# A change to a kernel

A Trainium2 kernel in raw Bass. Each change is traced through the code before it is run; then its result is given, and at the end why.

## The inputs

From the reference program:

~~~python
D_MODEL = 1024
BATCH = 1
SEQ = 1024
DEPTH = 1
DEC_BATCH = 8
DEC_SEQ = 8
PAST_LEN = 1024
PAGE_SIZE = 128
H_M = 4
DH_M = D_MODEL // 2 // H_M
W_M = H_M * DH_M
H_S = 8
DH_S = D_MODEL // 2 // H_S
W_S = H_S * DH_S
N_IN = 4 * W_M + 2 * H_M + 3 * W_S
MLSTM_CHUNK = 64
SB_QBLOCK = 128
SB_BIAS_INIT = -7.0
GATE_SOFTCAP = 15.0
PEER_HEADS = 8
PEER_NKEYS = 128
PEER_NEXPERTS = PEER_NKEYS * PEER_NKEYS
PEER_DKEY = 256
PEER_TOPK = 16
PEER_BLOCK = 128
EPS = 1e-6
kernel_name = 'hymba_mlstm_stickbreak_peer_step'
~~~

The reference program's inputs, by name, type and shape:

~~~text
x_prompt: float32 [1, 1024, 1024]
x_sample: float32 [8, 8, 1024]
cache_sb_k: float32 [1, 80, 128, 8, 64]
cache_sb_v: float32 [1, 80, 128, 8, 64]
state_mlstm_C: float32 [1, 8, 4, 128, 128]
state_mlstm_n: float32 [1, 8, 4, 128]
state_mlstm_m: float32 [1, 8, 4]
page_table: int32 [8, 8]
c_prompt: float32 [1, 1024]
c_sample: float32 [8, 1024]
w_ada: float32 [1, 1024, 6144]
b_ada: float32 [1, 6144]
norm_mix_g: float32 [1, 1024]
norm_ffn_g: float32 [1, 1024]
w_in: float32 [1, 1024, 3592]
b_gates: float32 [1, 8]
qnorm_g: float32 [1, 8, 64]
knorm_g: float32 [1, 8, 64]
sb_bias: float32 [1, 8]
mlstm_head_g: float32 [1, 4, 128]
w_out: float32 [1, 1024, 1024]
w_query: float32 [1, 1024, 2048]
sub_keys_a: float32 [1, 128, 128]
sub_keys_b: float32 [1, 128, 128]
expert_u: float32 [1, 16384, 1024]
expert_v: float32 [1, 16384, 1024]
~~~

## The kernel

This version passes the check below. Parts that the changes do not touch are left out, as marked.

~~~python
from contextlib import ExitStack
import numpy as np
import concourse.bass as bass
from concourse import mybir
ALU = mybir.AluOpType
ACT = mybir.ActivationFunctionType
AX = mybir.AxisListType
F32 = mybir.dt.float32
BF16 = mybir.dt.bfloat16
I32 = mybir.dt.int32
U32 = mybir.dt.uint32
ds = bass.ds
P = 128
D = 1024
KD = D // P
SEQ = 1024
NT = SEQ // P
NB = 8
SQ = 8
NS = NB * SQ
PAST = 1024
PAGE = 128
NPG = PAST // PAGE
HM, DM = 4, 128
HS, DS = 8, 64
WM, WS = HM * DM, HS * DS
NIN = 4 * WM + 2 * HM + 3 * WS
TT = SEQ + NS
# ... lines 29 to 33 left out
KX = PH * TK
HT = 32
D0, D1 = 4, 8
TD = (D1 - D0) * P
# ... lines 38 to 46 left out
EXP_LN = "natural_log_exp_and_others"
class Signal:
    def __init__(self, sem, per=1, ahead=0):
        self.sem, self.per, self.ahead = sem, per, ahead
    def at(self, k, n=None):
        return k * self.per + ((self.per if n is None else n) + self.ahead * self.per)
    def ago(self, k, n=None):
        return k * self.per + (self.per if n is None else n)
def build(nc, io):
    ctx = ExitStack()
    with ctx:
        scopes = [(ctx, [])]
        def sem(name):
            scope, held = scopes[-1]
            held.append(scope.enter_context(nc.semaphore(name)))
            return held[-1]
        def pool_dma_sem(name):
            return ctx.enter_context(nc.semaphore(name))
        def phase(run, **kw):
            with ExitStack() as scope:
                scopes.append((scope, []))
                run(**kw)
                _, held = scopes.pop()
                with nc.Block() as block:
                    @block.sync
                    def _(sp):
                        for s in held:
                            sp.sem_clear(s)
        def signal(name, per=1, ahead=0):
# ... lines 76 to 78 left out
        def reached(eng, sig, value):
            s = sig.sem if isinstance(sig, Signal) else sig
            eng.wait_ge(s, value)
            if not isinstance(value, int):
                eng.sem_inc(passed[id(eng)], 1)
        def prime(eng, *sigs):
            for s in sigs:
                eng.sem_inc(s.sem, s.ahead * s.per)
        def dram(name, shape, dt=F32):
            return nc.dram_tensor(name, shape, dt, kind="Internal").ap()
        mod_d = dram("mod_d", (1 + NB, 6 * D))
        mix_d = dram("mix_d", ((NT + 1) * P, 4 * WM))
        sq_d = dram("sq_d", ((NT + 1) * P, WS))
        x1_d = dram("x1_d", ((NT + 1) * P, D))
        shared = dict(nc=nc, pool_dma_sem=pool_dma_sem, io=io, sem=sem, signal=signal, reached=reached, prime=prime,
                      mod_d=mod_d, mix_d=mix_d, sq_d=sq_d, x1_d=x1_d)
        outer = ExitStack()
        with outer:
            def sbo(name, shape, dt=F32):
                return outer.enter_context(nc.sbuf_tensor(name, shape, dt))
# ... lines 99 to 110 stand in the diff
                 nc.sbuf_tensor("w_out_sb", [P, KD, D], F32) as w_out:
                shared.update(cols=cols, bm_rows=bm_rows, carry_all=carry_all, w_out=w_out)
                phase(gates, **shared)
                phase(prompt_mix, **shared)
                with nc.sbuf_tensor("hcat_s", [P, D], F32) as hcat_s, \
                     nc.sbuf_tensor("past_K", [P, 2, NPG, WS], F32) as Kp, \
                     nc.sbuf_tensor("past_V", [P, 2, NPG, WS], F32) as Vp, \
                     nc.sbuf_tensor("past_rows", [P, NB * NPG], I32) as rows:
                    shared.update(hcat_s=hcat_s, Kp=Kp, Vp=Vp, rows=rows, past_v_in=pool_dma_sem("past_v_in"),
                                  past_k_in=[pool_dma_sem(f"past_k_in{n}") for n in range(4)])
                    phase(sample_mlstm, **shared)
                    phase(sample_attention, **shared)
        G_d = dram("G_d", (TD // HT, P, NK, HT))
        hf_d = dram("hf_d", (hf_at(NT) + NS, D))
        sc_d = dram("sc_d", (len(GATHER_TILES) - 1, P, 2 * PH, NK))
        with nc.sbuf_tensor("XT", [P, KD, TD], F32) as XT,              nc.sbuf_tensor("ids", [P, 2, KX], I32) as ids,              nc.sbuf_tensor("pick_gates", [P, 2, KX], F32) as pick_gates:
# ... lines 127 to 245 stand in the diff
        sq_g, sk_g, hm_g = sb("sq_g", [P, WS]), sb("sk_g", [P, WS]), sb("hm_g", [P, WM])
        b_gate = sb("b_gate", [P, 2 * HM])
        square = sb("square", [P, 2, 512])
        og = sb("og", [P, 512])
        ssq, ssh = sb("ssq", [P, 1]), sb("ssh", [P, 2, HS])
        rstd, rsh = sb("rstd", [P, 1]), sb("rsh", [P, 2, HS])
        gt = sb("gt", [P, 4, 2 * HM])
# ... lines 253 to 262 stand in the diff
        proj = signal("proj", 8, 1)
        read_act, read_dve = signal("read_act", 4, 1), signal("read_dve", 3, 1)
        gate_a, gate_v, gate_t, gate_c = signal("gate_a", 2), signal("gate_v", 3), signal("gate_t"), signal("gate_c")
        head_a, head_v = signal("head_a", 4), signal("head_v", 2)
        og_v, og_a = signal("og_v"), signal("og_a")
# ... lines 268 to 299 stand in the diff
                for n, (sig, rise) in enumerate([(staged_dve, 1), (staged_dve, 2), (read_act, 1), (read_act, 2),
# ... lines 301 to 326 stand in the diff
                bank_free = [(read_act, read_act.ago(k, 3)), (read_act, read_act.ago(k, 4)),
                             (read_dve, read_dve.ago(k, 3)), (read_act, read_act.ago(k, 2)),
# ... lines 329 to 334 stand in the diff
                    if n == 0:
                        reached(pe, gate_v, gate_v.at(k, 3))
# ... lines 337 to 349 stand in the diff
                act.activation(rstd[:, :], ssq[:, :], ACT.Ln, scale=1.0 / D, bias=EPS)
                act.drain()
                act.activation(rstd[:, :], rstd[:, :], ACT.Exp, scale=-0.5).then_inc(rstd_done.sem, 1)
            def head_norm(k, w):
                reached(act, proj, proj.at(k, 2 + w))
                act.activation(square[:, w, :], ps_p[w][:, :], ACT.Square).then_inc(head_a.sem, 1)
                reached(act, head_v, head_v.at(k, w + 1))
                act.activation(rsh[:, w, :], ssh[:, w, :], ACT.Ln, scale=1.0 / DS, bias=EPS)
                act.drain()
# ... lines 359 to 366 stand in the diff
                act.activation(gt[:, 1, :], gt[:, 2, :], ACT.Exp, scale=-1.0)
                act.drain()
# ... lines 369 to 401 stand in the diff
                reached(dve, head_a, head_a.at(k, 2 * w + 1))
                dve.tensor_reduce(ssh[:, w, :], square[:, w, :].rearrange("p (h d) -> p h d", h=HS), AX.X, ALU.add).then_inc(head_v.sem, 1)
                reached(dve, head_a, head_a.at(k, 2 * w + 2))
                v = stage[:, w, :].rearrange("p (h d) -> p h d", h=HS)
                dve.tensor_tensor(v, ps_p[w][:, :].rearrange("p (h d) -> p h d", h=HS),
                                  rsh[:, w, :].unsqueeze(2).broadcast_to([P, HS, DS]), ALU.mult).then_inc(read_dve.sem, 1)
                dve.drain()
# ... lines 409 to 416 stand in the diff
                dve.tensor_scalar(gt[:, 0, :], gt[:, 0, :], -30.0 * CAP, 30.0 * CAP, ALU.max, ALU.min).then_inc(gate_v.sem, 1)
                reached(dve, gate_a, gate_a.at(k, 1))
                dve.tensor_scalar(gt[:, 2, :], gt[:, 1, :], 1.0, None, ALU.add)
                dve.drain()
                dve.reciprocal(gt[:, 2, :], gt[:, 2, :])
                dve.drain()
                dve.tensor_scalar(gt[:, 2, :], gt[:, 2, :], -2.0 * CAP, CAP, ALU.mult, ALU.add).then_inc(gate_v.sem, 1)
                reached(dve, gate_a, gate_a.at(k, 2))
# ... lines 425 to 427 left out
                dve.drain()
                dve.sem_inc(gate_v.sem, 1)
                reached(dve, stored, stored.ago(k))
# ... lines 431 to 441 stand in the diff
                dve.sem_inc(read_dve.sem, 1)
                reached(dve, og_a, og_a.at(k))
                dve.tensor_scalar(og[:, :], og[:, :], 1.0, None, ALU.add)
                dve.drain()
                dve.reciprocal(og[:, :], og[:, :])
                dve.drain()
# ... lines 448 to 455 stand in the diff
        sb = lambda n, s, d=F32: ctx.enter_context(nc.sbuf_tensor(n, s, d))
        ps = lambda n, s, d=F32: ctx.enter_context(nc.psum_tensor(n, s, d))
        go_on = sb("go_on", [HM, TT])
# ... lines 459 to 463 left out
        ps_k = [ps(f"ps_k{i}", [P, 4, P]) for i in range(3)]
        ps_y = ps("ps_y", [P, HM, NCH])
# ... lines 466 to 468 left out
        sample = lambda a: a[:, SEQ:TT].rearrange("p (c t) -> p c t", t=SQ)
        block = ctx.enter_context(nc.Block())
        @block.sync
        def _(sp):
            sp.dma_start(m_start[:, :], io["state_mlstm_m"].rearrange("a b h -> h (a b)"), allow_slow_non_contiguous=True).then_inc(m_in, 16)
            sp.wait_ge(stepped, 1)
            sp.dma_start(io["m_prompt"].rearrange("a b h -> h (a b)"), m_row[:, SEQ - 1:SEQ], allow_slow_non_contiguous=True).then_inc(m_out, 16)
            sp.dma_start(io["m_sample"].rearrange("a b h -> h (a b)"), sample(m_row)[:, :, SQ - 1], allow_slow_non_contiguous=True).then_inc(m_out, 16)
            sp.wait_ge(m_out, 32)
        @block.gpsimd
        def _(pool):
            pool.memset(sel_head[:, :, :], 0.0).then_inc(sel_made, 1)
            pool.wait_ge(sel_made, 1)
            pool.affine_select(out=sel_head[:, :, :], in_=sel_head[:, :, :], compare_op=ALU.not_equal, fill=1.0, base=0,
                               pattern=[[-1, HM], [0, P]], channel_multiplier=1).then_inc(sel_made, 1)
        @block.vector
        def _(dve):
            i_row, f_row = gate_rows[:, 0, :], gate_rows[:, 1, :]
# ... lines 487 to 515 left out
            for view, c0, c1, t in ((prompt, 0, NT, P), (sample, NT, NCH, SQ)):
                wide = lambda a: a[:, c0:c1].unsqueeze(2).broadcast_to([HM, c1 - c0, t])
# ... lines 518 to 520 left out
            dve.sem_inc(stepped, 1)
# ... lines 522 to 527 left out
        def _(act):
            act.preload_act_table_set(EXP_LN)
            act.wait_ge(stepped, 2)
            act.activation(kinds[32:32 + HM, :], kinds[32:32 + HM, :], ACT.Exp)
            act.activation(kinds[64:64 + HM, :], m_row[:, :], ACT.Exp, scale=-1.0)
            act.activation(kinds[96:96 + HM, :], kinds[96:96 + HM, :], ACT.Exp)
            act.activation(carry[:, :], carry[:, :], ACT.Exp)
            act.drain()
            act.sem_inc(exped, 1)
        @block.tensor
        def _(pe):
            pe.wait_ge(exped, 1)
            pe.wait_ge(sel_made, 2)
            for n in range(NT + 1):
                w = P if n < NT else NS
                pe.transpose(ps_k[n // 4][0:w, n % 4, :], kinds[:, n * P:n * P + w], ident[:, :])
            for h in range(HM):
                t = pe.matmul(ps_y[:, h, :], sel_head[:, h, :], carry[:, :], start=True, stop=True)
            t.then_inc(turned, 1)
def prompt_mix(nc, io, sem, mod_d, mix_d, sq_d, x1_d, ident, cols, bm_rows, carry_all, sel_head, w_out, **_):
    V1 = DM + 1
    SLOTS = NT * HS
    with ExitStack() as ctx:
        sb = lambda n, s, d=F32: ctx.enter_context(nc.sbuf_tensor(n, s, d))
        ps = lambda n, s, d=F32: ctx.enter_context(nc.psum_tensor(n, s, d))
# ... lines 553 to 556 left out
        after = sb("after", [P, P])
# ... lines 558 to 587 left out
        c_turned, c_ready, state_stored = sem("C_turned"), sem("C_ready"), sem("state_stored")
        block = ctx.enter_context(nc.Block())
        flat = lambda a: a.rearrange("a b t h d -> (a b t) (h d)")
        key_bufs = (lz[:, 0, :], lz[:, 1, :], zb[:, 0, :], zb[:, 1, :])
        width = lambda g: (g // HS + 1) * P
        by_act = lambda g: min(width(g) // P, 4)
        @block.sync
        def _(sp):
# ... lines 596 to 598 left out
            def load_sq(k):
                if k >= 1:
                    sp.wait_ge(t_sq, k)
                sp.dma_start(sq[:, :], sq_d[k * P:(k + 1) * P, :]).then_inc(sq_in, 16)
            def load(k):
                if k >= 1:
                    sp.wait_ge(mix_free, k)
                    sp.wait_ge(up_out, k)
                sp.dma_start(mx[:, :, :], mix_d[k * P:(k + 1) * P, :].rearrange("p (j n) -> p j n", j=4)).then_inc(mix_in, 16)
                sp.dma_start(v1[:, :, 0:DM], mix_d[k * P:(k + 1) * P, 2 * WM:3 * WM].rearrange("p (h n) -> p h n", h=HM)).then_inc(mix_in, 16)
            def load_x(k):
                if k >= 1:
                    sp.wait_ge(x1_stored, 16 * k)
                sp.dma_start(xr[:, :], io["x_prompt"][0, k * P:(k + 1) * P, :]).then_inc(xr_in, 16)
            def store(k):
                sp.wait_ge(x1_done, k + 1)
                sp.dma_start(x1_d[k * P:(k + 1) * P, :], xr[:, :]).then_inc(x1_stored, 16)
            load_sq(0)
            sp.dma_start(sb_bias[:, :], io["sb_bias"].broadcast_to([P, HS])).then_inc(bias_in, 16)
# ... lines 618 to 622 left out
            load_rows(sp, gate_a[:, :], mod_d, 2 * D, False).then_inc(gate_in, 16)
# ... lines 624 to 639 left out
        def _(pool):
            pool.memset(hide[:, :], 0.0)
            pool.memset(after[:, :], 0.0)
            pool.memset(ident_h[:, :], 0.0)
            pool.drain()
            pool.affine_select(out=hide[:, :], in_=hide[:, :], compare_op=ALU.is_gt, fill=HIDE, base=0,
                               pattern=[[-1, P]], channel_multiplier=1)
            pool.affine_select(out=after[:, :], in_=after[:, :], compare_op=ALU.is_ge, fill=HIDE, base=0,
                               pattern=[[1, P]], channel_multiplier=-1)
            pool.affine_select(out=ident_h[:, :], in_=ident_h[:, :], compare_op=ALU.not_equal, fill=1.0, base=0,
                               pattern=[[-1, P]], channel_multiplier=1)
            pool.drain()
            pool.sem_inc(masks, 1)
        @block.tensor
        def _(pe):
            banks = (psZ[:, 0:512], psZ[:, 512:1024], psA[:, 0:512], psA[:, 512:1024])
            n = 0
            for half in range(2):
                pe.wait_ge(k_in[half], 32)
                for pair in range(HS // 2):
# ... lines 660 to 665 left out
                    ins.then_inc(k_turned, 1)
# ... lines 667 to 765 left out
            for g in range(SLOTS + HS):
# ... lines 767 to 779 left out
                if g == SLOTS - 2:
                    for h in range(HM):
                        t = pe.transpose(psE[:, h * P:(h + 1) * P], Cn[:, h, 0:DM], ident[:, :])
                    t.then_inc(c_turned, 1)
        @block.scalar
        def _(act):
            act.preload_act_table_set(EXP_LN)
            def keep_queries(k):
                act.wait_ge(t_sq, k + 1)
                act.activation(QT[:, k % 2, :, :], psE[:, :].rearrange("p (h t) -> p h t", h=HM), ACT.Copy).then_inc(c_sq, 1)
            def softplus(g):
# ... lines 791 to 800 left out
                act.activation(l, l, ACT.Ln, bias=1.0).then_inc(l_done, 1)
            def weights(g):
                a = A[:, g % 2, 0:width(g)]
                act.wait_ge(d_done, g + 1)
                act.activation(a, a, ACT.Exp).then_inc(a_done, 1)
            def keep_turned(g):
# ... lines 807 to 810 left out
                act.activation(AT[:, g % 2, 0:n, :], psA[:, 0:n * P].rearrange("p (j t) -> p j t", t=P), ACT.Copy).then_inc(at_act, 1)
            def norm(k):
# ... lines 813 to 818 left out
                act.activation(ssq[:, :], ssq[:, :], ACT.Exp, scale=-0.5).then_inc(rs_done, 1)
            keep_queries(0)
            for g in range(SLOTS + HS):
                k, s = divmod(g, HS)
                if k < NT and s == 1:
                    act.wait_ge(t_qk, k + 1)
                    act.activation(qkT[:, 0:HM, :], psC[:, 0:512].rearrange("p (h t) -> p h t", h=HM), ACT.Copy).then_inc(c_qk_a, 1)
# ... lines 826 to 962 left out
    at = bass.IndirectOffsetOnAxis(rows[:, g * 2 * NPG + n:g * 2 * NPG + n + 1], 0)
# ... lines 964 to 967 left out
        sb = lambda n, s, d=F32: ctx.enter_context(nc.sbuf_tensor(n, s, d))
        ps = lambda n, s, d=F32: ctx.enter_context(nc.psum_tensor(n, s, d))
# ... lines 970 to 978 left out
        own = sb("s_own", [P, NB, NS])
# ... lines 980 to 993 left out
        here = slice(SEQ, SEQ + NS)
        block = ctx.enter_context(nc.Block())
        @block.sync
        def _(sp):
            sp.dma_start(table[:, :], io["page_table"].rearrange("b j -> (b j)").unsqueeze(0).broadcast_to([P, NB * NPG])).then_inc(table_in, 16)
            sp.dma_start(mx[:, :, :], mix_d[here, :].rearrange("p (j n) -> p j n", j=4)).then_inc(loaded, 16)
            sp.dma_start(n_in[:, :], io["state_mlstm_n"].rearrange("a b h k -> (a b h) k")).then_inc(loaded, 16)
            sp.dma_start(C[:, :, :], io["state_mlstm_C"].rearrange("a b h v k -> v (a b h) k")).then_inc(loaded, 16)
            sp.wait_ge(ones_set, 1)
            sp.dma_start(v1[:, :, 0:DM], mix_d[here, 2 * WM:3 * WM].rearrange("p (h n) -> p h n", h=HM)).then_inc(loaded, 16)
            sp.wait_ge(up_c, NB)
            sp.dma_start(io["C_sample"].rearrange("a b h v k -> v (a b h) k"), C[:, :, :]).then_inc(kept, 16)
            sp.wait_ge(act_d, 6)
            sp.dma_start(io["n_sample"].rearrange("a b h k -> (a b h) k"), n_rows[:, :]).then_inc(kept, 16)
            sp.wait_ge(kept, 32)
# ... lines 1009 to 1176 left out
        sb = lambda n, s, d=F32: ctx.enter_context(nc.sbuf_tensor(n, s, d))
        ps = lambda n, s, d=F32: ctx.enter_context(nc.psum_tensor(n, s, d))
# ... lines 1179 to 1186 left out
        own16, own = sb("a_own16", [P, 2, HS]), sb("a_own", [P, HS])
# ... lines 1188 to 1191 left out
        bias = sb("a_bias", [P, 1])
# ... lines 1193 to 1203 left out
        block = ctx.enter_context(nc.Block())
        flat = lambda a: a.rearrange("a b t h d -> (a b t) (h d)")
        @block.sync
        def _(sp):
            sp.dma_start(qn[:, :], sq_d[SEQ:SEQ + NS, :]).then_inc(own_in, 16)
            sp.dma_start(kn[:, :], flat(io["k_sample"])).then_inc(own_in, 16)
            for b in range(2):
                sp.dma_start(bias[b * 64:(b + 1) * 64, :], io["sb_bias"].rearrange("a h -> h a")
                             .broadcast_to([HS, SQ]), allow_slow_non_contiguous=True).then_inc(bias_in, 16)
            for g in range(G):
                if g >= 1:
                    sp.wait_ge(o_out, g)
                sp.dma_start(Vn[:, :, :], flat(io["v_sample"])[g * 16:(g + 1) * 16, :].rearrange("(b q) n -> q b n", q=SQ)).then_inc(vn_in, 16)
                if g == 0:
                    load_rows(sp, gate_a[:, :], mod_d, 2 * D, True).then_inc(fin_in, 16)
                    sp.dma_start(xr[:, :], io["x_sample"].rearrange("b q d -> (b q) d")).then_inc(fin_in, 16)
            sp.wait_ge(x1_done, 1)
            sp.dma_start(x1_d[SEQ:SEQ + NS, :], xr[:, :]).then_inc(x1_kept, 16)
            sp.wait_ge(x1_kept, 16)
# ... lines 1223 to 1458 left out
        sb = lambda n, s, d=F32, new=sb: new(f"{name}_{n}", s, d)
# ... lines 1460 to 1529 left out
    rows = lambda k: P if k < NT else NS
# ... lines 1531 to 1544 left out
        sb = lambda n, s, d=F32: ctx.enter_context(nc.sbuf_tensor(n, s, d))
        ps = lambda n, s, d=F32: ctx.enter_context(nc.psum_tensor(n, s, d))
        ident = sb("r_ident", [P, P])
# ... lines 1548 to 1550 left out
        gain, shift = sb("r_gain", [P, D]), sb("r_shift", [P, D])
# ... lines 1552 to 1557 left out
        ssq, rstd = sb("r_ssq", [P, 1]), sb("r_rstd", [P, 1])
# ... lines 1559 to 1562 left out
        mods_in, sub_in, set_up, sub_t, sub_c = sem("r_mods_in"), sem("sub_in"), sem("r_setup"), sem("sub_t"), sem("sub_c")
        x_in, x_free, wq_in = [sem(f"r_x_in{i}") for i in range(2)], sem("r_x_free"), [sem(f"wq_in{i}") for i in range(2)]
# ... lines 1565 to 1570 left out
        block = ctx.enter_context(nc.Block())
        turned = lambda k, js: XT[:, js, (k - D0) * P:(k - D0 + 1) * P] if is_dense(k) else hT_g[:, js, 0:rows(k)]
        scores = lambda k: sc[:, (k - D0) % 2] if is_dense(k) else sg
        before = lambda k: max(asked.index(m) for m in GS if asked.index(m) < asked.index(k))
# ... lines 1575 to 1580 left out
            def load(i):
                k = asked[i]
                if i >= 2:
                    sp.wait_ge(x_free, i - 1)
                if k == NT:
                    sp.wait_ge(x_free, i)
                    load_rows(sp, gain[0:NS, :], mod_d, 4 * D, True).then_inc(mods_in, 16)
                    load_rows(sp, shift[0:NS, :], mod_d, 3 * D, True).then_inc(mods_in, 16)
                sp.dma_start(xp[0:rows(k), i % 2, :], x1_d[k * P:k * P + rows(k), :]).then_inc(x_in[i % 2], 16)
# ... lines 1590 to 1631 left out
        def _(pool):
            pool.iota(number_i[:, :], [[1, NK]], base=0, channel_multiplier=0)
            pool.iota(c.far_i[:, :], [[1, NC]], base=0, channel_multiplier=0)
            pool.memset(ident[:, :], 0.0)
            pool.drain()
            pool.affine_select(out=ident[:, :], in_=ident[:, :], compare_op=ALU.not_equal, fill=1.0, base=0,
                               pattern=[[-1, P]], channel_multiplier=1)
            pool.drain()
            pool.sem_inc(set_up, 1)
# ... lines 1641 to 1859 left out
        sb = lambda n, s, d=F32: ctx.enter_context(nc.sbuf_tensor(n, s, d))
        ps = lambda n, s, d=F32: ctx.enter_context(nc.psum_tensor(n, s, d))
        ident = sb("e_ident", [P, P])
# ... lines 1863 to 1886 left out
        block = ctx.enter_context(nc.Block())
# ... lines 1888 to 2187 left out
def kernel(**inputs):
# ... lines 2189 to 2191 left out
    arrays, io = {}, {}
    for name in _INS:
        a = np.ascontiguousarray(inputs[name])
        arrays[f"in_{name}"] = a
        io[name] = nc.dram_tensor(f"in_{name}", a.shape, mybir.dt.from_np(a.dtype), kind="ExternalInput").ap()
    for name, shape in _OUTS:
        io[name] = nc.dram_tensor(f"out_{name}", shape, F32, kind="ExternalOutput").ap()
# ... lines 2199 to 2201 left out
~~~

## The check

Each version is built for the chip and then run in the instruction-level simulator with its race detector on. The run must end, and the outputs must be finite and agree with the reference within bounds. A version can fail by a data race, a semaphore race, a deadlock, NaN or inf, wrong values, a read of memory that it has not written, or a refusal by the build. The simulator fills memory that was never written with NaN and refuses most reads of bytes that still belong to an earlier tile. The race detector takes semaphore waits and drains, with what follows from them, as order. Queue order serves between TensorE's matmuls and transposes, except in the row-tile case below; on another engine it does not order a compute instruction's write after an earlier compute instruction's read, whatever the distance. It also counts as data races, when nothing orders them, two engines on one PSUM bank and 32-partition quadrant, reads included; two matmuls from different row tiles of one tiling mode into one bank and quadrant; and two Pool instructions in which different Q7 cores both read or both write the same 16 partitions, the cores being counted from each operand's start partition. A wait on an engine's compute instruction covers its earlier compute instructions. Most reads of SBUF or PSUM bytes last written under another tensor's name are refused, padding included.

## Change 1, to the kernel above

~~~diff
--- before.py
+++ after.py
@@ -99,12 +99,8 @@
             ident = sbo("ident", [P, P])
             gate_rows = sbo("gate_rows", [HM, 2, TT])
             sel_head = sbo("sel_head", [HM, HM, P])
-            w_in_loaded = sem("w_in_loaded")
-            shared.update(sel_head=sel_head, ident=ident, gate_rows=gate_rows, w_in_loaded=w_in_loaded)
-            with nc.sbuf_tensor("w_in_sb", [P, KD, NIN], F32) as w_in_sb:
-                shared.update(w_in_sb=w_in_sb)
-                phase(modulation, **shared)
-                phase(projection, **shared)
+            shared.update(sel_head=sel_head, ident=ident, gate_rows=gate_rows)
+            phase(projection, **shared)
             with nc.sbuf_tensor("cols", [P, NT + 1, P], F32) as cols, \
                  nc.sbuf_tensor("bm_rows", [HM, TT], F32) as bm_rows, \
                  nc.sbuf_tensor("carry_all", [P, HM, NT + NB], F32) as carry_all, \
@@ -127,119 +123,25 @@
             shared.update(XT=XT, G_d=G_d, hf_d=hf_d, sc_d=sc_d, ids=ids, pick_gates=pick_gates)
             phase(routing, **shared)
             phase(apply, **shared)
-def modulation(nc, io, sem, pool_dma_sem, signal, reached, prime, mod_d, ident, w_in_sb, w_in_loaded, **_):
-    NC_, CH = 6 * D // 512, 512
-    NBUF = 3
-    with ExitStack() as ctx:
-        sb = lambda n, s, d=F32: ctx.enter_context(nc.sbuf_tensor(n, s, d))
-        ps = lambda n, s, d=F32: ctx.enter_context(nc.psum_tensor(n, s, d))
-        R = 1 + NB
-        c_rows = sb("c_rows", [R, D])
-        e_rows = sb("e_rows", [R, D])
-        silu_c = sb("silu_c", [R, D])
-        c_cols = sb("c_cols", [P, KD, R])
-        w_ada = sb("w_ada", [P, NBUF, KD, CH])
-        b_rows = sb("b_rows", [R, 2, CH])
-        g_rows = sb("g_rows", [R, 2, CH])
-        mod_rows = sb("mod_rows", [R, 2, CH])
-        ps_c = ps("ps_c", [P, KD, 16])
-        ps_m = ps("ps_m", [P, 2, CH])
-        c_in, w_in = sem("c_in"), [sem(f"w_ada_in{i}") for i in range(NBUF)]
-        b_in = [pool_dma_sem(f"b_ada_in{i}") for i in range(2)]
-        ident_done, silu_step, c_turned, c_copied = sem("ident_done"), sem("silu_step"), sem("c_turned"), sem("c_copied")
-        mod_summed, mod_added, mod_stored = sem("mod_summed"), sem("mod_added"), [pool_dma_sem(f"mod_stored{i}") for i in range(2)]
-        gains = {2: io["norm_mix_g"], 3: io["norm_mix_g"], 8: io["norm_ffn_g"], 9: io["norm_ffn_g"]}
-        block = ctx.enter_context(nc.Block())
-        @block.sync
-        def _(sp):
-            sp.dma_start(c_rows[0:1, :], io["c_prompt"]).then_inc(c_in, 16)
-            sp.dma_start(c_rows[1:R, :], io["c_sample"]).then_inc(c_in, 16)
-            for n in range(NC_):
-                if n >= NBUF:
-                    sp.wait_ge(mod_summed, n - NBUF + 1)
-                sp.dma_start(w_ada[:, n % NBUF], io["w_ada"][0, :, n * CH:(n + 1) * CH]
-                             .rearrange("(k p) n -> p k n", p=P)).then_inc(w_in[n % NBUF], 16)
-            sp.dma_start(w_in_sb[:, :, :], io["w_in"][0].rearrange("(k p) n -> p k n", p=P)).then_inc(w_in_loaded, 16)
-        def store_mod(eng, n):
-            eng.wait_ge(mod_added, n + 1)
-            eng.dma_start(mod_d[:, n * CH:(n + 1) * CH], mod_rows[:, n % 2, :]).then_inc(mod_stored[n % 2], 16)
-        @block.gpsimd
-        def _(pool):
-            pool.memset(ident[:, :], 0.0).then_inc(ident_done, 1)
-            pool.wait_ge(ident_done, 1)
-            pool.affine_select(out=ident[:, :], in_=ident[:, :], compare_op=ALU.not_equal, fill=1.0, base=0,
-                               pattern=[[-1, P]], channel_multiplier=1).then_inc(ident_done, 1)
-            for n in range(NC_):
-                if n >= 2:
-                    pool.wait_ge(mod_added, n - 1)
-                bias = io["b_ada"][0:1, n * CH:(n + 1) * CH].broadcast_to([R, CH])
-                pool.dma_start(b_rows[:, n % 2, :], bias).then_inc(b_in[n % 2], 16)
-                if n in gains:
-                    c0 = (n % 2) * CH
-                    pool.dma_start(g_rows[:, n % 2, :], gains[n][0:1, c0:c0 + CH].broadcast_to([R, CH])).then_inc(b_in[n % 2], 16)
-                if n >= 1:
-                    store_mod(pool, n - 1)
-            store_mod(pool, NC_ - 1)
-            pool.wait_ge(mod_stored[0], 16 * NC_ // 2)
-            pool.wait_ge(mod_stored[1], 16 * NC_ // 2)
-        @block.scalar
-        def _(act):
-            act.preload_act_table_set(EXP_LN)
-            act.wait_ge(silu_step, 1)
-            act.activation(e_rows[:, :], silu_c[:, :], ACT.Exp, scale=-1.0).then_inc(silu_step, 1)
-        @block.vector
-        def _(dve):
-            dve.wait_ge(c_in, 32)
-            dve.tensor_scalar(silu_c[:, :], c_rows[:, :], -80.0, None, ALU.max).then_inc(silu_step, 1)
-            dve.wait_ge(silu_step, 2)
-            dve.tensor_scalar(e_rows[:, :], e_rows[:, :], 1.0, None, ALU.add)
-            dve.drain()
-            dve.reciprocal(e_rows[:, :], e_rows[:, :])
-            dve.drain()
-            dve.tensor_tensor(silu_c[:, :], c_rows[:, :], e_rows[:, :], ALU.mult).then_inc(silu_step, 1)
-            dve.wait_ge(c_turned, 1)
-            dve.tensor_copy(c_cols[:, :, :], ps_c[:, :, 0:R]).then_inc(c_copied, 1)
-            rows_in = [0, 0]
-            for n in range(NC_):
-                rows_in[n % 2] += 16 + 16 * (n in gains)
-                dve.wait_ge(b_in[n % 2], rows_in[n % 2])
-                dve.wait_ge(mod_summed, n + 1)
-                if n >= 2:
-                    dve.wait_ge(mod_stored[n % 2], 16 * (n // 2))
-                out = mod_rows[:, n % 2, :]
-                ins = dve.tensor_tensor(out, ps_m[0:R, n % 2, :], b_rows[:, n % 2, :], ALU.add)
-                if n in gains:
-                    dve.drain()
-                    ins = dve.scalar_tensor_tensor(out=out, in0=out, scalar=1.0, in1=g_rows[:, n % 2, :],
-                                                   op0=ALU.add, op1=ALU.mult)
-                ins.then_inc(mod_added, 1)
-        @block.tensor
-        def _(pe):
-            pe.wait_ge(ident_done, 2)
-            pe.wait_ge(silu_step, 3)
-            for k in range(KD):
-                t = pe.transpose(ps_c[:, k, 0:R], silu_c[:, k * P:(k + 1) * P], ident[0:R, 0:R])
-            t.then_inc(c_turned, 1)
-            pe.wait_ge(c_copied, 1)
-            for n in range(NC_):
-                pe.wait_ge(w_in[n % NBUF], 16 * (n // NBUF + 1))
-                if n >= 2:
-                    pe.wait_ge(mod_added, n - 1)
-                for k in range(KD):
-                    m = pe.matmul(ps_m[0:R, n % 2, :], c_cols[:, k, :], w_ada[:, n % NBUF, k, :], start=k == 0, stop=k == KD - 1)
-                m.then_inc(mod_summed, 1)
 def load_rows(eng, dst, mod_d, col, sample):
     if sample:
         src = mod_d[1:1 + NB, col:col + D].unsqueeze(1).broadcast_to([NB, SQ, D])
     else:
         src = mod_d[0:1, col:col + D].broadcast_to([P, D])
     return eng.dma_start(dst, src)
-def projection(nc, io, sem, signal, reached, prime, mod_d, mix_d, sq_d, ident, w_in_sb, w_in_loaded, gate_rows, **_):
+def projection(nc, io, sem, pool_dma_sem, signal, reached, prime, mod_d, mix_d, sq_d, ident, gate_rows, **_):
+    CH, NBUF, R = 256, 4, 1 + NB
+    NC_, NCOL = 6 * D // CH, 2 * D // CH
     with ExitStack() as ctx:
         sb = lambda n, s, d=F32: ctx.enter_context(nc.sbuf_tensor(n, s, d))
         ps = lambda n, s, d=F32: ctx.enter_context(nc.psum_tensor(n, s, d))
+        w_in_sb = sb("w_in_sb", [P, KD, NIN])
+        w_ada = sb("w_ada", [P, NBUF, KD, CH])
+        b_rows, g_rows, mod_rows = sb("b_rows", [R, CH]), sb("g_rows", [R, CH]), sb("mod_rows", [R, CH])
+        bg_rows, bg = sb("bg_rows", [3 * KD, P]), sb("bg_cols", [P, 3 * KD])
+        c_cols = sb("c_cols", [P, KD, R])
+        shift, gain = sb("shift", [P, KD, R]), sb("gain", [P, KD, R])
         x = sb("x", [P, D])
-        gain, shift = sb("gain", [P, D]), sb("shift", [P, D])
         h = sb("h", [P, D])
         hT = sb("hT", [P, 2, KD, P])
         stage = sb("stage", [P, 7, 512])
@@ -253,10 +155,22 @@
         ps_t = ps("ps_t", [P, KD, P])
         ps_p = [ps(f"ps_p{i}", [P, 512]) for i in range(4)]
         ps_g = ps("ps_g", [P, 512])
-        ps_r = ps("ps_r", [HM, 2, P])
+        ps_m = ps("ps_m", [P, 512])
+        ps_r = ps_g[0:HM, 256:512].rearrange("p (r t) -> p r t", r=2)
+        ps_c = ps_t[:, 0, :].rearrange("p (k r) -> p k r", r=16)
+        ps_bg = ps_t[:, KD // 2, 0:3 * KD]
+        ps_col = ps_m[:, 0:2 * KD * 16].rearrange("p (j r) -> p j r", r=16)
+        rows_of = lambda n: stage[0:R, 2 * n:2 * n + 2, :].rearrange("p a b -> p (a b)")
+        c_rows, e_rows, silu_c = rows_of(0), rows_of(1), rows_of(2)
         S0 = 4 * WM + 2 * HM
         starts = [S0, S0 + WS, S0 + 2 * WS, 0, WM, 2 * WM, 3 * WM]
-        consts_in, mods_in = sem("consts_in"), sem("mods_in")
+        pieces = [(4 * WM, 2 * HM)] + [(c0, 512) for c0 in starts]
+        gains = range(4 * D // CH, 5 * D // CH)
+        c_in, bg_in, w_ada_in, w_in_in = sem("c_in"), sem("bg_in"), [sem(f"w_ada_in{i}") for i in range(NBUF)], [sem(f"w_in_in{i}") for i in range(len(pieces))]
+        w_more_in, b_in, mod_stored = [pool_dma_sem(f"w_ada_more{i}") for i in range(NBUF)], pool_dma_sem("b_ada_in"), pool_dma_sem("mod_stored")
+        ident_done, silu_step, c_turned, c_copied = sem("ident_done"), sem("silu_step"), sem("c_turned"), sem("c_copied")
+        mod_summed, cols_made, mod_added = sem("mod_summed"), sem("cols_made"), sem("mod_added")
+        consts_in = sem("consts_in")
         x_in, x_free = signal("x_in", 16), signal("x_free", 1, 1)
         ssq_done, rstd_done, h_done = signal("ssq_done"), signal("rstd_done"), signal("h_done")
         h_turned, hT_act, hT_dve = signal("h_turned"), signal("hT_act"), signal("hT_dve")
@@ -268,32 +182,27 @@
         staged_dve = signal("staged_dve", 3)
         stored = signal("stored", 16 * 7, 1)
         block = ctx.enter_context(nc.Block())
-        def tiles(eng, tile):
-            with eng.Fori(0, NT // 2) as pair:
-                tile(pair * 2, 0)
-                tile(pair * 2 + 1, 1)
-            tile(NT, 0, more=False)
+        ada = lambda n: io["w_ada"][0, :, n * CH:(n + 1) * CH].rearrange("(k p) n -> p k n", p=P)
         @block.sync
         def _(sp):
             prime(sp, stored)
-            for dst, src, w in ((sq_g, "qnorm_g", WS), (sk_g, "knorm_g", WS), (hm_g, "mlstm_head_g", WM)):
-                sp.dma_start(dst[:, :], io[src].rearrange("a h d -> a (h d)").broadcast_to([P, w])).then_inc(consts_in, 16)
-            sp.dma_start(b_gate[:, :], io["b_gates"].broadcast_to([P, 2 * HM])).then_inc(consts_in, 16)
-            load_rows(sp, gain[:, :], mod_d, D, False).then_inc(mods_in, 16)
-            load_rows(sp, shift[:, :], mod_d, 0, False).then_inc(mods_in, 16)
-            def load(k, sample):
+            sp.dma_start(c_rows[0:1, :], io["c_prompt"]).then_inc(c_in, 16)
+            sp.dma_start(c_rows[1:R, :], io["c_sample"]).then_inc(c_in, 16)
+            for n in range(NBUF):
+                sp.dma_start(w_ada[:, n], ada(n)).then_inc(w_ada_in[n], 16)
+            sp.dma_start(bg_rows[0:2 * KD, :], io["b_ada"][0:1, 0:2 * D].rearrange("a (j p) -> (a j) p", p=P)).then_inc(bg_in, 16)
+            sp.dma_start(bg_rows[2 * KD:3 * KD, :], io["norm_mix_g"].rearrange("a (j p) -> (a j) p", p=P)).then_inc(bg_in, 16)
+            def load(k):
                 reached(sp, x_free, x_free.ago(k))
-                if sample:
-                    load_rows(sp, gain[0:NS, :], mod_d, D, True).then_inc(mods_in, 16)
-                    load_rows(sp, shift[0:NS, :], mod_d, 0, True).then_inc(mods_in, 16)
-                    sp.wait_ge(mods_in, 64)
+                if k == NT:
                     sp.dma_start(x[0:NS, :], io["x_sample"].rearrange("b q d -> (b q) d")).then_inc(x_in.sem, 16)
                 else:
-                    sp.dma_start(x[:, :], io["x_prompt"][0, ds(k * P, P), :]).then_inc(x_in.sem, 16)
-            def store(k, sample):
+                    sp.dma_start(x[:, :], io["x_prompt"][0, k * P:(k + 1) * P, :]).then_inc(x_in.sem, 16)
+            def store(k):
+                sample = k == NT
                 rows = NS if sample else P
                 flat = lambda a: a.rearrange("a b t h d -> (a b t) (h d)")
-                out_at, here = (ds(0, rows) if sample else ds(k * P, rows)), ds(k * P, rows)
+                out_at, here = slice(0, rows) if sample else slice(k * P, k * P + rows), slice(k * P, k * P + rows)
                 dst = [sq_d[here, :], flat(io["k_sample" if sample else "k_prompt"])[out_at, :],
                        flat(io["v_sample" if sample else "v_prompt"])[out_at, :]]
                 dst += [mix_d[here, j * WM:(j + 1) * WM] for j in range(4)]
@@ -301,26 +210,80 @@
                                                  (read_act, 3), (read_act, 4), (staged_dve, 3)]):
                     reached(sp, sig, sig.at(k, rise))
                     sp.dma_start(dst[n], stage[0:rows, n, :]).then_inc(stored.sem, 16)
-            load(0, False)
-            with sp.Fori(0, NT - 1) as k:
-                load(k + 1, False)
-                store(k, False)
-            load(NT, True)
-            store(NT - 1, False)
-            store(NT, True)
+            load(0)
+            for n in range(NBUF, NCOL):
+                sp.wait_ge(mod_summed, n - NBUF + 1)
+                sp.dma_start(w_ada[:, n % NBUF], ada(n)).then_inc(w_ada_in[n % NBUF], 16)
+            for dst, src, w in ((sq_g, "qnorm_g", WS), (sk_g, "knorm_g", WS), (hm_g, "mlstm_head_g", WM)):
+                sp.dma_start(dst[:, :], io[src].rearrange("a h d -> a (h d)").broadcast_to([P, w])).then_inc(consts_in, 16)
+            sp.dma_start(b_gate[:, :], io["b_gates"].broadcast_to([P, 2 * HM])).then_inc(consts_in, 16)
+            for n, (c0, w) in enumerate(pieces):
+                sp.dma_start(w_in_sb[:, :, c0:c0 + w], io["w_in"][0, :, c0:c0 + w].rearrange("(k p) n -> p k n", p=P)).then_inc(w_in_in[n], 16)
+            for k in range(NT + 1):
+                if k < NT:
+                    load(k + 1)
+                store(k)
             sp.wait_ge(stored.sem, stored.at(NT))
+        @block.gpsimd
+        def _(pool):
+            pool.memset(ident[:, :], 0.0).then_inc(ident_done, 1)
+            pool.wait_ge(ident_done, 1)
+            pool.affine_select(out=ident[:, :], in_=ident[:, :], compare_op=ALU.not_equal, fill=1.0, base=0,
+                               pattern=[[-1, P]], channel_multiplier=1).then_inc(ident_done, 1)
+            pool.wait_ge(mod_summed, NCOL)
+            pool.wait_ge(w_in_in[len(pieces) - 2], 16)
+            for n in range(NCOL, NCOL + NBUF):
+                pool.dma_start(w_ada[:, n % NBUF], ada(n)).then_inc(w_more_in[n % NBUF], 16)
+            for n in range(NCOL, NC_):
+                if n > NCOL:
+                    pool.wait_ge(mod_added, n - NCOL)
+                pool.dma_start(b_rows[:, :], io["b_ada"][0:1, n * CH:(n + 1) * CH].broadcast_to([R, CH])).then_inc(b_in, 16)
+                if n in gains:
+                    c0 = (n - gains[0]) * CH
+                    pool.dma_start(g_rows[:, :], io["norm_ffn_g"][0:1, c0:c0 + CH].broadcast_to([R, CH])).then_inc(b_in, 16)
+                pool.wait_ge(mod_added, n - NCOL + 1)
+                pool.dma_start(mod_d[:, n * CH:(n + 1) * CH], mod_rows[:, :]).then_inc(mod_stored, 16)
+                if n + NBUF < NC_:
+                    pool.dma_start(w_ada[:, n % NBUF], ada(n + NBUF)).then_inc(w_more_in[n % NBUF], 16)
+            pool.wait_ge(mod_stored, 16 * (NC_ - NCOL))
         @block.tensor
         def _(pe):
             prime(pe, proj)
-            pe.wait_ge(w_in_loaded, 16)
+            pe.wait_ge(ident_done, 2)
+            pe.wait_ge(silu_step, 3)
+            for k in range(KD):
+                pe.transpose(ps_c[:, k, 0:R], silu_c[:, k * P:(k + 1) * P], ident[0:R, 0:R])
+            pe.wait_ge(bg_in, 32)
+            pe.transpose(ps_bg, bg_rows[:, :], ident[0:3 * KD, 0:3 * KD]).then_inc(c_turned, 1)
+            pe.wait_ge(c_copied, 1)
+            def mod_columns(n):
+                pe.wait_ge(w_ada_in[n % NBUF], 16 * (n // NBUF + 1))
+                for u in range(CH // P):
+                    for k in range(KD):
+                        m = pe.matmul(ps_col[:, n * CH // P + u, 0:R], w_ada[:, n % NBUF, k, u * P:(u + 1) * P], c_cols[:, k, :], start=k == 0, stop=k == KD - 1)
+                m.then_inc(mod_summed, 1)
+            def mod_row(n):
+                pe.wait_ge(w_more_in[n % NBUF], 16 * ((n - NCOL) // NBUF + 1))
+                if n == NCOL:
+                    pe.wait_ge(cols_made, 1)
+                else:
+                    pe.wait_ge(mod_added, n - NCOL)
+                for k in range(KD):
+                    m = pe.matmul(ps_m[0:R, 0:CH], c_cols[:, k, :], w_ada[:, n % NBUF, k, :], start=k == 0, stop=k == KD - 1)
+                m.then_inc(mod_summed, 1)
             def turn(k):
                 reached(pe, h_done, h_done.at(k))
                 for j in range(KD):
                     t = pe.transpose(ps_t[:, j, :], h[:, j * P:(j + 1) * P], ident[:, :])
                 t.then_inc(h_turned.sem, 1)
-            def tile(k, b, more=True):
-                reached(pe, hT_act, hT_act.at(k))
+            def tile(k, b):
+                if k < NT:
+                    reached(pe, hT_act, hT_act.at(k))
                 reached(pe, hT_dve, hT_dve.at(k))
+                if k == 0:
+                    pe.wait_ge(w_in_in[0], 16)
+                else:
+                    reached(pe, gate_c, gate_c.at(k - 1))
                 for j in range(KD):
                     m = pe.matmul(ps_g[:, 0:2 * HM], hT[:, b, j, :], w_in_sb[:, j, 4 * WM:4 * WM + 2 * HM], start=j == 0, stop=j == KD - 1)
                 m.then_inc(proj.sem, 1)
@@ -329,6 +292,8 @@
                              (read_dve, read_dve.at(k, 1)), (read_dve, read_dve.at(k, 2)), (read_act, read_act.at(k, 1))]
                 for n, c0 in enumerate(starts):
                     reached(pe, *bank_free[n])
+                    if k == 0:
+                        pe.wait_ge(w_in_in[n + 1], 16)
                     for j in range(KD):
                         m = pe.matmul(ps_p[n % 4][:, :], hT[:, b, j, :], w_in_sb[:, j, c0:c0 + 512], start=j == 0, stop=j == KD - 1)
                     m.then_inc(proj.sem, 1)
@@ -337,13 +302,22 @@
                         for r in range(2):
                             t = pe.transpose(ps_r[:, r, :], gt[:, 3, r * HM:(r + 1) * HM], ident[:, :])
                         t.then_inc(gate_t.sem, 1)
-                    if n == 4 and more:
+                    if n == 0 and k >= 1:
+                        mod_row(NCOL + 2 * (k - 1))
+                    if n == 4 and k < NT:
                         turn(k + 1)
+                    if n == 5 and k >= 1:
+                        mod_row(NCOL + 2 * (k - 1) + 1)
             turn(0)
-            tiles(pe, tile)
+            for n in range(NCOL):
+                mod_columns(n)
+            for k in range(NT + 1):
+                tile(k, k % 2)
         @block.scalar
         def _(act):
             act.preload_act_table_set(EXP_LN)
+            act.wait_ge(silu_step, 1)
+            act.activation(e_rows, silu_c, ACT.Exp, scale=-1.0).then_inc(silu_step, 1)
             prime(act, read_act)
             def norm(k):
                 reached(act, ssq_done, ssq_done.at(k))
@@ -359,8 +333,12 @@
                 act.activation(rsh[:, w, :], rsh[:, w, :], ACT.Exp, scale=-0.5).then_inc(head_a.sem, 1)
             def keep_turned(k, b):
                 reached(act, h_turned, h_turned.at(k))
-                act.activation(hT[:, b, 0:KD // 2, :], ps_t[:, 0:KD // 2, :], ACT.Copy).then_inc(hT_act.sem, 1)
-            def tile(k, b, more=True):
+                if k == 0:
+                    act.wait_ge(cols_made, 1)
+                for j in range(KD // 2):
+                    t = act.activation(hT[:, b, j, :], ps_t[:, j, :], ACT.Identity, scale=gain[:, j, 0:1], bias=shift[:, j, 0:1])
+                t.then_inc(hT_act.sem, 1)
+            def tile(k, b):
                 reached(act, gate_v, gate_v.at(k, 1))
                 act.activation(gt[:, 1, :], gt[:, 0, :], ACT.Exp, scale=2.0 / CAP).then_inc(gate_a.sem, 1)
                 reached(act, gate_v, gate_v.at(k, 2))
@@ -369,33 +347,63 @@
                 act.activation(gt[:, 1, :], gt[:, 1, :], ACT.Ln, bias=1.0).then_inc(gate_a.sem, 1)
                 head_norm(k, 0)
                 head_norm(k, 1)
-                if more:
+                if k < NT:
                     norm(k + 1)
                 reached(act, stored, stored.ago(k))
                 for n in (2, 3, 4, 5):
                     reached(act, proj, proj.at(k, 2 + n))
                     scale = DM ** -0.5 if n == 4 else 1.0
                     act.activation(stage[:, n, :], ps_p[n % 4][:, :], ACT.Copy, scale=scale).then_inc(read_act.sem, 1)
-                    if n == 4 and more:
+                    if n == 4 and k + 1 < NT:
                         keep_turned(k + 1, 1 - b)
                 reached(act, og_v, og_v.at(k))
                 act.activation(og[:, :], og[:, :], ACT.Exp, scale=-1.0).then_inc(og_a.sem, 1)
             norm(0)
             keep_turned(0, 0)
-            tiles(act, tile)
+            for k in range(NT + 1):
+                tile(k, k % 2)
         @block.vector
         def _(dve):
             prime(dve, x_free, read_dve)
-            dve.wait_ge(consts_in, 64)
+            dve.wait_ge(c_in, 32)
+            dve.tensor_scalar(silu_c, c_rows, -80.0, None, ALU.max).then_inc(silu_step, 1)
+            dve.wait_ge(silu_step, 2)
+            dve.tensor_scalar(e_rows, e_rows, 1.0, None, ALU.add)
+            dve.drain()
+            dve.reciprocal(e_rows, e_rows)
+            dve.drain()
+            dve.tensor_tensor(silu_c, c_rows, e_rows, ALU.mult).then_inc(silu_step, 1)
+            dve.wait_ge(c_turned, 1)
+            dve.tensor_copy(c_cols[:, :, :], ps_c[:, :, 0:R])
+            dve.tensor_copy(bg[:, :], ps_bg)
+            dve.drain()
+            dve.sem_inc(c_copied, 1)
+            def columns():
+                wide = lambda n: bg[:, n * KD:(n + 1) * KD].unsqueeze(2).broadcast_to([P, KD, R])
+                dve.wait_ge(mod_summed, NCOL)
+                dve.tensor_tensor(shift[:, :, :], ps_col[:, 0:KD, 0:R], wide(0), ALU.add)
+                dve.tensor_tensor(gain[:, :, :], ps_col[:, KD:2 * KD, 0:R], wide(1), ALU.add)
+                dve.drain()
+                dve.scalar_tensor_tensor(out=gain[:, :, :], in0=gain[:, :, :], scalar=1.0, in1=wide(2), op0=ALU.add, op1=ALU.mult)
+                dve.drain()
+                dve.sem_inc(cols_made, 1)
+            def add_row(n):
+                more = NCOL + len(range(NCOL, n))
+                dve.wait_ge(b_in, 16 * (n - NCOL + 1 + len([m for m in gains if m <= n])))
+                dve.wait_ge(mod_summed, more + 1)
+                if n > NCOL:
+                    dve.wait_ge(mod_stored, 16 * (n - NCOL))
+                ins = dve.tensor_tensor(mod_rows[:, :], ps_m[0:R, 0:CH], b_rows[:, :], ALU.add)
+                if n in gains:
+                    dve.drain()
+                    ins = dve.scalar_tensor_tensor(out=mod_rows[:, :], in0=mod_rows[:, :], scalar=1.0, in1=g_rows[:, :], op0=ALU.add, op1=ALU.mult)
+                ins.then_inc(mod_added, 1)
             def norm(k):
                 reached(dve, x_in, x_in.at(k))
-                dve.wait_ge(mods_in, 32)
                 dve.tensor_tensor_reduce(h[:, :], x[:, :], x[:, :], 1.0, 0.0, ALU.mult, ALU.add, ssq[:, :]).then_inc(ssq_done.sem, 1)
                 reached(dve, rstd_done, rstd_done.at(k))
                 dve.drain()
-                dve.scalar_tensor_tensor(out=h[:, :], in0=x[:, :], scalar=rstd[:, 0:1], in1=gain[:, :], op0=ALU.mult, op1=ALU.mult)
-                dve.drain()
-                dve.tensor_tensor(h[:, :], h[:, :], shift[:, :], ALU.add).then_inc(h_done.sem, 1)
+                dve.tensor_scalar(h[:, :], x[:, :], rstd[:, 0:1], None, ALU.mult).then_inc(h_done.sem, 1)
                 dve.drain()
                 dve.sem_inc(x_free.sem, 1)
             def head_norm(k, w, g):
@@ -409,8 +417,17 @@
                 dve.tensor_tensor(stage[:, w, :], stage[:, w, :], g[:, :], ALU.mult).then_inc(staged_dve.sem, 1)
             def keep_turned(k, b):
                 reached(dve, h_turned, h_turned.at(k))
-                dve.tensor_copy(hT[:, b, KD // 2:KD, :], ps_t[:, KD // 2:KD, :]).then_inc(hT_dve.sem, 1)
-            def tile(k, b, more=True):
+                if k < NT:
+                    for j in range(KD // 2, KD):
+                        t = dve.tensor_scalar(hT[:, b, j, :], ps_t[:, j, :], gain[:, j, 0:1], shift[:, j, 0:1], ALU.mult, ALU.add)
+                    t.then_inc(hT_dve.sem, 1)
+                else:
+                    seqs = lambda a: a[:, :, 0:NS].rearrange("p j (s q) -> p j s q", q=SQ)
+                    own = lambda a: a[:, :, 1:R].unsqueeze(3).broadcast_to([P, KD, NB, SQ])
+                    dve.tensor_tensor(seqs(hT[:, b]), seqs(ps_t), own(gain), ALU.mult)
+                    dve.drain()
+                    dve.tensor_tensor(seqs(hT[:, b]), seqs(hT[:, b]), own(shift), ALU.add).then_inc(hT_dve.sem, 1)
+            def tile(k, b):
                 reached(dve, proj, proj.at(k, 1))
                 dve.tensor_tensor(gt[:, 0, :], ps_g[:, 0:2 * HM], b_gate[:, :], ALU.add)
                 dve.drain()
@@ -431,11 +448,15 @@
                 head_norm(k, 0, sq_g)
                 head_norm(k, 1, sk_g)
                 reached(dve, gate_t, gate_t.at(k))
-                width = P if more else NS
-                dve.tensor_copy(gate_rows[:, :, ds(k * P, width)], ps_r[:, :, 0:width]).then_inc(gate_c.sem, 1)
-                if more:
+                width = P if k < NT else NS
+                dve.tensor_copy(gate_rows[:, :, k * P:k * P + width], ps_r[:, :, 0:width]).then_inc(gate_c.sem, 1)
+                if k >= 1:
+                    add_row(NCOL + 2 * (k - 1))
+                if k < NT:
                     norm(k + 1)
                     keep_turned(k + 1, 1 - b)
+                if k >= 1:
+                    add_row(NCOL + 2 * (k - 1) + 1)
                 reached(dve, proj, proj.at(k, 8))
                 dve.tensor_scalar(og[:, :], ps_p[6 % 4][:, :], -80.0, None, ALU.max).then_inc(og_v.sem, 1)
                 dve.drain()
@@ -448,8 +469,11 @@
                 dve.tensor_tensor(stage[:, 6, :], og[:, :], hm_g[:, :], ALU.mult).then_inc(staged_dve.sem, 1)
                 dve.drain()
             norm(0)
+            columns()
             keep_turned(0, 0)
-            tiles(dve, tile)
+            dve.wait_ge(consts_in, 64)
+            for k in range(NT + 1):
+                tile(k, k % 2)
 def gates(nc, io, sem, signal, reached, ident, gate_rows, cols, bm_rows, carry_all, sel_head, **_):
     NCH = NT + NB
     with ExitStack() as ctx:
~~~

### Trace

1. Hunks, in the diff's order.
- Setup: `modulation` and the outer `w_in_loaded`/`w_in_sb` scope go, and `projection` runs alone.
- Allocations: local `w_in_sb`, `w_ada` (4 slots of 256 columns), `b_rows`, `g_rows`, `mod_rows`, `bg_rows`, `bg`, `c_cols`, and small `shift`/`gain` `[P, 8, 9]`.
- PSUM: `ps_m` is new. `ps_r` moves into `ps_g`, `ps_c`/`ps_bg` into `ps_t`, and `ps_col` into `ps_m`. `c_rows`, `e_rows`, `silu_c` are views of `stage`.
- Sync: new load order, static loops, `w_in` in 8 pieces.
- Pool: builds `ident`, streams `w_ada` chunks 8..23, and stores to `mod_d`.
- PE: `mod_columns`, `mod_row`, a wait on `gate_c`, no `hT_act` wait at k = 8.
- ACT: the silu exp, and affine in `keep_turned`, skipped for k = 8.
- DVE: silu, `columns`, `add_row`, a shorter `norm`, and `keep_turned` with affine and a sample form.

2. Space. Outer: 512 + 8704 + 2048 = 11264 bytes. `w_in_sb` is 8·3592·4 = 114944 and `w_ada` 32768. The three row buffers take 3072, and `bg_rows`, `bg`, `c_cols`, `shift`, `gain` 512+96+288+576 = 1472. `x` and `h` take 8192, `hT` 8192, `stage` 14336. The norm gains take 6144, `b_gate` 32, `square` and `og` 6144, the small ones 264. The sum is 206824. The Trainium skill (SBUF) gives about 208 KiB usable, 212992, so about 6 KiB remains. PSUM: `ps_t` 2, `ps_p` 4, `ps_g` 1, `ps_m` 1, which is 8 banks.

3. Start-up. DVE waits `c_in` 32 and raises `silu_step` to 1; ACT raises it to 2; DVE to 3; PE transposes `silu_c` into `ps_c` (bank 0 of `ps_t`) and `bg_rows` into `ps_bg` (bank 1), then `c_turned`. DVE copies, drains, and increments `c_copied`. PE waits it before `turn(0)` overwrites `ps_t`. `bg_rows` has all 24 rows written, 16 and 8, and `bg_in` 32 covers both. Can a size-1 leading dim with pitch 6·D be merged in `"a (j p) -> (a j) p"`? The dim holds one row, so its stride addresses nothing; the merge is meaningful, though the builder's own treatment is not printed.

4. Does reusing `stage` collide? Tile 0's first write to `stage[:, 0]` is on DVE after its `c_turned` wait. That follows PE's wait on `silu_step` 3, set by the last read of `c_rows` and `e_rows`. ACT writes `stage[:, 2..5]` only after `proj` increments, which follow PE's transposes of `silu_c`. Ordered.

5. Column modulation. NCOL = 8, CH = 256. `mod_columns(n)` waits `w_ada_in[n % 4]` at 16 for n = 0..3 and 32 for 4..7. Sync reloads slot 0 after `mod_summed` 1 and slot 3 (n = 7) after 4. PE reaches `mod_columns(0)` after `turn(0)`, which needs `x`; `load(0)` is issued before Sync's first `mod_summed` wait, so no cycle. j = 2n+u runs 0..15, 9 columns each at pitch 16, 256 columns. Each group closes before the next `start`. By the Trainium skill (PSUM) `first_mm` clears bits and not data, so earlier columns keep their values. `shift` takes j 0..7 (b_ada 0..D), `gain` j 8..15 plus 1 times `norm_mix_g`: the same formula as the old chunks 0..3. DVE drains before `cols_made`.

6. Normalisation. `h` is now `x * rstd`, and gain and shift are per partition after the transpose, since partition p of block j is feature 128j+p. ACT waits `cols_made` at k = 0 and uses Identity with pointer scale and bias; the activation page lists identity among fillers in every set. DVE reads its own drained `gain`. `norm(k+1)` rewrites `h` after DVE's `h_turned` wait for k, so PE has read it. `x_free` comes after a drain.

7. Sample tile, k = 8, b = 0. ACT writes nothing, and DVE writes all eight j blocks, columns 0..63. Is DVE's overwrite of ACT's half from k = 6 ordered? `h_turned(8)` comes from PE in tile 7, after PE's waits on `hT_act(6)` and its tile 6 reads. Columns 64..127 hold tile 6 values, written under the same name and finite; stores take 64 rows. Index s+1 for sequence s with 8 repeats matches `load_rows`. The tensor_tensor has three free dims (8, 8, 8), which fits the 3-D patterns named for this instruction. One input is in PSUM, the other in SBUF. It spans two banks, and ACT touches neither then. The in-place add follows a drain. PE waits only `hT_dve(8)`, which covers everything.

8. `ps_r` inside `ps_g`. The gate matmul of tile k writes the bank; DVE reads it before `gate_v` 3; PE's transposes wait `gate_v.at(k, 3)`. DVE then copies `ps_r` and raises `gate_c`; the next gate matmul waits `gate_c.at(k - 1)`, value k. DVE reaches that increment from tile k-1's first matmuls only, so there is neither bank conflict nor cycle.

9. Row modulation. Tile k, 1..8, handles n = 8+2(k-1) and the next: 16 rows, 8..23. First trip: n = 8 waits `w_more_in[0]` 16 and `cols_made`, so DVE has read `ps_col`. `mod_summed` becomes 9; `add_row(8)` waits `more + 1` = 9 and `b_in` 16. Middle: n = 16 waits `w_more_in[0]` 48, `mod_added` 8, `b_in` 16·(9+1) = 160, `mod_summed` 17, `mod_stored` 128. Pool has issued eight bias loads before it, plus one bias and one gain: 160. Last: n = 23 waits `w_more_in[3]` 64, four loads. `b_in` is 16·(16+4) = 320.

10. Reuse in that stream. Pool rewrites `b_rows` and `g_rows` after `mod_added` n-8, stores after n-7, and reloads `w_ada` slot n % 4 after that same wait, which follows PE's matmul through DVE's `mod_summed` wait. DVE rewrites `mod_rows` only after every previous store. Each store issues after the earlier one was seen complete, so the shared `mod_stored` cannot be met by another transfer's partial increments. The first four Pool loads wait `mod_summed` 8. `norm_ffn_g` covers chunks 16..19, columns 4D..5D, as before. Later printed readers of `mod_d` use 2D, 3D and 4D, all still written.

11. Can PE and DVE lock? In tile k PE does piece 0, transposes, first `mod_row`, pieces 1..4, `turn(k+1)`, piece 5, second `mod_row`. The first `mod_row` needs the second `mod_added` of tile k-1, which DVE does after `keep_turned(k)` and before waiting `proj.at(k-1, 8)`. DVE does the first `add_row`, `norm(k+1)`, `keep_turned(k+1)`, the second `add_row`. `turn(k+1)` needs `h_done`, with `rstd` from ACT's `norm(k+1)`, placed after its head norms. PE's second `mod_row` needs from DVE the first `add_row`, done earlier. Closed. At k = 8 turn and norm drop out on all three engines.

12. Sync. `load(k+1)` waits `x_free` k+2, given by prime plus `norm(0..k)`; `norm(k)` runs in tile k-1, before anything of `store(k)`. All `w_in` pieces are issued before the tile loop, with PE waiting each at k = 0. `consts_in` 64 precedes the DVE tiles.

13. No failure follows. The riskiest access is `ps_r` sharing a bank with the gate matmul, closed by `reached(pe, gate_c, gate_c.at(k - 1))`. Residual doubt lies in the size-1 rearrange of `b_ada`, the three-free-dim broadcast, and 6 KiB of space. The forecast is a pass.

Verdict before the run: it passes the check (chance of passing: 80 in 100).

### Result

The version passed the check. It also gave the right result on a Trainium2 chip.

## Why change 1 passed

A near version failed with a data race:

~~~text
RaceCondition: Single-core race (core 0)
WRITE(w_ada) without proper synchronization with prior op READ(w_ada) which is PE instruction #82, but this WRITE is only synchronized with PE instructions through #81. The current op is SDMA packets on SWDGE queue 0 (qPoolDynamic) engines 0,1,2,3,4,5,6,7,8,9,10,11,12,13,14,15 (#0 on engine 0).
Prior Instruction I-412 :  PE Matmult wait:S[w_ada_in0]>=32 out=[dt.float32@ps_m_set+128:[[512, 128], [1, 9]]] in=[dt.float32@c_cols_set:[[72, 128], [1, 9]], dt.float32@w_ada_set:[[8192, 128], [1, 128]]] start_tensor_calc=True stop_tensor_calc=False tile_size=(128, 128) tile_position=(0, 0) 
[cut]
~~~

From that version to this one:

~~~diff
--- before.py
+++ after.py
@@ -231,4 +231,5 @@
             pool.affine_select(out=ident[:, :], in_=ident[:, :], compare_op=ALU.not_equal, fill=1.0, base=0,
                                pattern=[[-1, P]], channel_multiplier=1).then_inc(ident_done, 1)
+            pool.wait_ge(mod_summed, NCOL)
             pool.wait_ge(w_in_in[len(pieces) - 2], 16)
             for n in range(NCOL, NCOL + NBUF):
~~~

The weakest place is the hand-over of the four `w_ada` slots from Sync to Pool. Pool's first loads, n = 8..11, overwrite slots 0..3, which `mod_columns(4)` to `mod_columns(7)` read last. The line `pool.wait_ge(mod_summed, NCOL)` waits for 8, raised by the last matmul of chunk 7, so every column read is finished.

The near version lacked that line and kept only `pool.wait_ge(w_in_in[len(pieces) - 2], 16)`. That load is issued by Sync after its last `mod_summed` wait, `n - NBUF + 1` = 4 at n = 7. It therefore orders Pool after chunks 0..3 only.

The message fits. The prior matmul waits `w_ada_in0` at 32 and writes `ps_m` at 128 = 8·16, so it is chunk 4, first column block. PE work before it is 8 + 1 transposes, 8 in `turn(0)` and 4·16 matmuls: 81, the count through which the write was synchronized.

The deciding rule comes from the code and the message: a DMA may overwrite a slot last read by another engine's compute only once waits or drains, or what follows from them, cover that last reader.

The trace in hindsight. Step 10 holds the deciding check: "The first four Pool loads wait `mod_summed` 8". It does not show that the `w_in_in` wait alone would cover only chunks 0..3, and step 13 names the `ps_r` bank as riskiest instead.

Step 8 is false in "from tile k-1's first matmuls only": before tile k-1's `gate_c`, DVE also waits on ACT's `gate_a` and `head_a`, on `stored.ago(k - 1)` and on `gate_t`; ACT's `head_a` in turn follows its own waits on `proj` up to `proj.at(k - 1, 3)`. None of these needs tile k's gate matmul, so no cycle arises.

The space sum recounts to 206824, and 160 and 320 for `b_in` hold. The result settles the doubts on the size-1 rearrange, the broadcast and space.

To carry over. When a buffer ring passes from one issuing engine to another, check that the new issuer waits for the last reader of every slot; of other engines' compute reads, a wait on a later DMA of the old issuer covers only those that the issuer's own waits had covered.
